# A change to a kernel

A Trainium2 kernel in Tile for eight cores. Each change is traced through the code before it is run; then its result is given, and at the end why.

## The inputs

From the reference program:

~~~python
D_MODEL = 1024
BATCH = 1
SEQ = 1024
DEPTH = 1
SB_HEADS = 8
SB_HEAD_DIM = 64
SB_WIDTH = SB_HEADS * SB_HEAD_DIM
SB_QBLOCK = 128
DN_HEADS = 8
DN_KEY_DIM = 64
DN_VAL_DIM = 128
DN_QK_WIDTH = DN_HEADS * DN_KEY_DIM
DN_V_WIDTH = DN_HEADS * DN_VAL_DIM
DN_CONV_CH = 2 * DN_QK_WIDTH + DN_V_WIDTH
DN_CONV_WIDTH = 4
DN_CHUNK = 64
D_FF = 2816
FFN_CONV_WIDTH = 3
NORM_EPS = 1e-6
L2_EPS = 1e-6
IN_SIZES = (3 * SB_WIDTH, DN_CONV_CH, DN_V_WIDTH, DN_HEADS, DN_HEADS, 2 * D_MODEL)
IN_WIDTH = int(sum(IN_SIZES))
IN_SPLITS = tuple(int(s) for s in np.cumsum(IN_SIZES)[:-1])
kernel_name = "hybrid_stickbreak_gdn_convffn_block"
_drawn_inputs = setup_float32
def setup_float32(seed: int = 0) -> dict:
    key = jax.random.key(0)
    ks = jax.random.split(key, 24)
    f32 = jnp.float32
    nrm = lambda k, shape, fan_in: jax.random.normal(k, shape, f32) * (fan_in ** -0.5)
    gain = lambda k, shape: 1.0 + 0.02 * jax.random.normal(k, shape, f32)
    x = jax.random.normal(ks[0], (BATCH, SEQ, D_MODEL), f32)
    c = jax.random.normal(ks[1], (BATCH, D_MODEL), f32)
    w_ada = nrm(ks[2], (DEPTH, D_MODEL, 6 * D_MODEL), D_MODEL)
    b_ada = 0.02 * jax.random.normal(ks[3], (DEPTH, 6 * D_MODEL), f32)
    norm1_w = gain(ks[4], (DEPTH, D_MODEL))
    w_in = nrm(ks[5], (DEPTH, D_MODEL, IN_WIDTH), D_MODEL)
    dn_conv_w = nrm(ks[6], (DEPTH, DN_CONV_WIDTH, DN_CONV_CH), DN_CONV_WIDTH)
    dn_A_log = jnp.log(jax.random.uniform(ks[7], (DEPTH, DN_HEADS), f32, 1.0, 16.0))
    dt = jnp.exp(jax.random.uniform(ks[8], (DEPTH, DN_HEADS), f32, jnp.log(0.001), jnp.log(0.1)))
    dn_dt_bias = dt + jnp.log(-jnp.expm1(-dt))
    dn_norm_w = gain(ks[9], (DEPTH, DN_VAL_DIM))
    w_proj_sb = nrm(ks[10], (DEPTH, SB_WIDTH, D_MODEL), SB_WIDTH)
    w_proj_dn = nrm(ks[11], (DEPTH, DN_V_WIDTH, D_MODEL), DN_V_WIDTH)
    w_out = nrm(ks[12], (DEPTH, D_MODEL, D_MODEL), D_MODEL)
    norm2_w = gain(ks[13], (DEPTH, D_MODEL))
    w_ffn_in = nrm(ks[14], (DEPTH, D_MODEL, 2 * D_FF), D_MODEL)
    ffn_conv_w = nrm(ks[15], (DEPTH, FFN_CONV_WIDTH, 2 * D_FF), FFN_CONV_WIDTH)
    ffn_conv_b = 0.02 * jax.random.normal(ks[16], (DEPTH, 2 * D_FF), f32)
    w_ffn_out = nrm(ks[17], (DEPTH, D_FF, D_MODEL), D_FF)
    final_norm_w = gain(ks[18], (D_MODEL,))
    return {"x": x, "c": c, "w_ada": w_ada, "b_ada": b_ada, "norm1_w": norm1_w, "w_in": w_in,
            "dn_conv_w": dn_conv_w, "dn_A_log": dn_A_log, "dn_dt_bias": dn_dt_bias,
            "dn_norm_w": dn_norm_w, "w_proj_sb": w_proj_sb, "w_proj_dn": w_proj_dn, "w_out": w_out,
            "norm2_w": norm2_w, "w_ffn_in": w_ffn_in, "ffn_conv_w": ffn_conv_w,
            "ffn_conv_b": ffn_conv_b, "w_ffn_out": w_ffn_out, "final_norm_w": final_norm_w}
def setup_float32(seed=0):
    import zlib
    import numpy as np
    out = dict(_drawn_inputs(seed))
    spreads = {}
    factors = {'norm1_w': 4.805,
     'dn_norm_w': 8.0,
     'norm2_w': 12.351,
     'ffn_conv_b': 15.165,
     'final_norm_w': 8.489}
    for name, (base, spread) in spreads.items():
        noise = np.random.default_rng([zlib.crc32(name.encode()), seed]).standard_normal(out[name].shape)
        drawn = base * np.exp(spread * noise) if base else spread * noise
        out[name] = __import__('jax').numpy.asarray(drawn.astype(out[name].dtype))
    for name, factor in factors.items():
        out[name] = (out[name] * factor).astype(out[name].dtype)
    return out
def setup_inputs():
    return {k: jnp.asarray(v).astype(jnp.bfloat16) for k, v in setup_float32(0).items()}
~~~

## The kernel

This version passes the check below. Parts that the changes do not touch are left out, as marked.

~~~python
import numpy as np
import concourse.bass as bass
from concourse import mybir
from concourse.libnrt import PhysicalAddress
from concourse.replica_groups import get_dma_mask_from_physical, logical_to_physical_core_id
BF = mybir.dt.bfloat16
F32 = mybir.dt.float32
F32R = mybir.dt.float32r
I32 = mybir.dt.int32
ALU = mybir.AluOpType
ACT = mybir.ActivationFunctionType
AX = mybir.AxisListType
RG = [list(range(8))]
ALLAX = ("core_a", "core_b", "hbm")
NEG = -1.0e30
DBG = None
def input_shard_spec():
    return {
        "c": (None, ALLAX),
        "w_ada": (None, ALLAX, None),
        "dn_A_log": (None, ALLAX),
        "dn_dt_bias": (None, ALLAX),
    }
def _consts():
    p = np.arange(128)[:, None]
    f = np.arange(128)[None, :]
    same = (p // 64) == (f // 64)
    c = {}
# ... lines 29 to 37 left out
    c["nM2"] = np.where(((p // 64) == (f // 64)) & (p // 32 > f // 32), -1.0, 0.0)
    bfc = np.concatenate([c[k] for k in BFC], axis=1)
    fc = {}
    fc["TT"] = np.where(same & (p <= f), 1.0, 0.0)
# ... lines 42 to 44 left out
    fc["CB"] = (p >= 64) * np.ones((1, 128))
    f32c = np.concatenate([fc[k] for k in FC], axis=1)
    return bfc.astype(np.float32), f32c.astype(np.float32)
SLOT = {'AT': 0, 'A1': 1, 'N1': 8, 'N2': 9, 'IAT': 2, 'A2': 3, 'A2T': 4, 'P1T': 5, 'A4': 0, 'A4T': 1, 'P2T': 2, 'A8': 3, 'X0T': 4, 'X0': 5, 'Y1': 0, 'X1T': 1, 'X1': 2, 'Y2': 3}
BFC = ["ident", "sbmask", "negU", "negones", "decmask", "nbd16T", "nbd16", "nM1", "nM2"]
FC = ["TT", "BO", "nBO", "CA", "CB"]
def kernel(tc, ins, outs):
    import ml_dtypes
    nc = tc.nc
    V, S, G, T, SP = nc.vector, nc.scalar, nc.gpsimd, nc.tensor, nc.sync
    pid = nc.partition_id()
    bfc_np, f32c_np = _consts()
    bft = nc.inline_tensor(bfc_np.astype(ml_dtypes.bfloat16), name="bf_consts")
    f32t = nc.inline_tensor(f32c_np, name="f32_consts")
    with tc.sbuf_pool(name="sb", bufs=1) as sb, \
            tc.psum_pool(name="pa", bufs=2) as psA, \
            tc.psum_pool(name="pg", bufs=4) as psG, \
            tc.psum_pool(name="pb", bufs=2) as psB:
        cur = [sb]
        def t(name, shape, dt=BF, tag=None, pool=None):
            return (pool or cur[0]).tile(shape, dt, name=name, tag=tag or name)
        pools = {"A": psA, "G": psG, "B": psB}
        rot = [0]
        def p1(shape=(128, 512), dt=F32, k="G"):
            if k in "*+":
                k = ("GAGB" if k == "*" else "GGBGBG")[rot[0] % (4 if k == "*" else 6)]
                rot[0] += 1
            return pools[k].tile(list(shape), dt, name="p" + k, tag="p" + k)
        def nosync(later, earlier):
            tc.add_manual_dep(later.ins if hasattr(later, "ins") else later, (earlier.ins if hasattr(earlier, "ins") else earlier).name,
                              mybir.DependencyInfo(mybir.DependencyClass.NoSync, mybir.DependencyReason.DATA), reason="order")
        def warm(n, src):
            pp = p1(k="A")
            for _ in range(n):
                T.matmul(pp[:], lhsT=ident, rhs=src, start=True, stop=True)
        def tt(eng, out, a, b, op):
            return eng.tensor_tensor(out, a, b, op=op)
        def rsqrt(name, x, n, scale, eps):
            a = t(name + "_a", [128, n], F32)
            ah = t(name + "_h", [128, n], F32)
            y = t(name + "_y", [128, n], F32)
            w = t(name + "_w", [128, n], F32)
            V.tensor_scalar(a[:], x, float(scale), float(eps), op0=ALU.mult, op1=ALU.add)
            V.tensor_scalar(y[:].bitcast(I32), a[:].bitcast(I32), 1, None, op0=ALU.logical_shift_right)
            V.tensor_scalar(ah[:], a[:], -0.5, None, op0=ALU.mult)
            V.tensor_scalar(y[:].bitcast(I32), y[:].bitcast(I32), -1.0, float(0x5F3759DF), op0=ALU.mult, op1=ALU.add)
            for _ in range(2):
                if n == 1:
                    V.scalar_tensor_tensor(w[:], y[:], ah[:], y[:], op0=ALU.mult, op1=ALU.mult)
                else:
                    tt(V, w[:], y[:], y[:], ALU.mult)
                    tt(V, w[:], w[:], ah[:], ALU.mult)
                V.scalar_tensor_tensor(y[:], w[:], 1.5, y[:], op0=ALU.add, op1=ALU.mult)
            return y
        def exchange(out, in_, **pat):
            with tc.collective(replica_groups=RG, shared_outs=[out], sems=1) as cc:
                (recv,) = cc.sems
                inc = cc.remote_dma_broadcast_einops(out, in_, remote_sem=recv, **pat)
                cc.wait_inc(recv, inc, acquire=[out])
        cvec = t("cvec", [128, 1])
        SP.dma_start(out=cvec[:], in_=ins["c"][0, :].unsqueeze(1))
# ... lines 106 to 108 left out
        S.dma_start(out=wada[:, 0:2048], in_=ins["w_ada"][0, :, 0:2048])
        cb = t("cb", [128, len(BFC) * 128])
        S.dma_start(out=cb[:, 0:128], in_=bft[:, 0:128])
        C = {k: cb[:, i * 128:(i + 1) * 128] for i, k in enumerate(BFC)}
# ... lines 113 to 117 left out
        G.dma_start(out=rows[0:48, :], in_=ins["b_ada"][0].rearrange("(b p) -> b p", p=128))
        G.dma_start(out=rows[48:56, :], in_=ins["norm1_w"][0].rearrange("(b p) -> b p", p=128))
        G.dma_start(out=rows[56:64, :], in_=ins["norm2_w"][0].rearrange("(b p) -> b p", p=128))
        G.dma_start(out=rows[64:68, 0:64], in_=cw[:, bass.ds(pid * 64, 64)])
        G.dma_start(out=rows[64:68, 64:128], in_=cw[:, bass.ds(pid * 64 + 512, 64)])
        G.dma_start(out=rows[68:72, :], in_=cw[:, bass.ds(pid * 128 + 1024, 128)])
        fc = t("fc", [128, len(FC) * 128], F32)
        F = {k: fc[:, i * 128:(i + 1) * 128] for i, k in enumerate(FC)}
# ... lines 126 to 132 left out
        gated = [SP.dma_start(out=wba[:], in_=wi[:, :, 4608:4624])]
        SP.dma_start(out=wgqk[:, :, 0:64], in_=wi[:, :, bass.ds(pid * 64 + 1536, 64)])
        SP.dma_start(out=wgqk[:, :, 64:128], in_=wi[:, :, bass.ds(pid * 64 + 2048, 64)])
        SP.dma_start(out=wgv[:], in_=wi[:, :, bass.ds(pid * 128 + 2560, 128)])
        SP.dma_start(out=adt[:, 0:1], in_=ins["dn_A_log"][0:1, 0:1].partition_broadcast(128))
        SP.dma_start(out=adt[:, 1:2], in_=ins["dn_dt_bias"][0:1, 0:1].partition_broadcast(128))
        SP.dma_start(out=cb[:, 128:], in_=bft[:, 128:])
        SP.dma_start(out=fc[:], in_=f32t[:])
        SP.dma_start(out=wtok[:, :, 0:128], in_=wi[:, :, bass.ds(pid * 128 + 4624, 128)])
        SP.dma_start(out=wtok[:, :, 128:256], in_=wi[:, :, bass.ds(pid * 128 + 5648, 128)])
        SP.dma_start(out=wtok[:, :, 256:384], in_=wi[:, :, bass.ds(pid * 128 + 3584, 128)])
        SP.dma_start(out=wtok[:, :, 384:448], in_=wi[:, :, bass.ds(pid * 64 + 1024, 64)])
        SP.dma_start(out=wsqk[:, :, 0:64], in_=wi[:, :, bass.ds(pid * 64, 64)])
        SP.dma_start(out=wsqk[:, :, 64:128], in_=wi[:, :, bass.ds(pid * 64 + 512, 64)])
        dnw = t("dnw", [128, 128])
        dnwh = t("dnwh", [128, 128])
# ... lines 149 to 165 left out
        cth = t("cth", [128, 1], F32)
        S.activation(cth[:], cvec[:], ACT.Tanh, scale=0.5)
        V.scalar_tensor_tensor(cact[:], cth[:], 1.0, cvec[:], op0=ALU.add, op1=ALU.mult)
        mod = t("mod", [128, 48], F32)
        def mod_send(part, b0, b1):
            n = b1 - b0
            mp = p1((128, n), k="B")
            for b in range(b0, b1):
                T.matmul(mp[:, b - b0:b - b0 + 1], lhsT=wada[:, b * 128:(b + 1) * 128], rhs=cact[:], start=True, stop=True)
            msend = t(f"msend{part}", [128, n], F32)
            V.tensor_scalar(msend[:], mp[:], 0.5, None, op0=ALU.mult)
            mrecv = t(f"mrecv{part}", [128, 8, n], F32, tag=None if part == 0 else "inv0_0")
            exchange(mrecv[:], msend[:], repeat="R p b -> S p R b")
            return mrecv
        def mod_sum(mrecv, b0, b1):
            V.tensor_reduce(mod[:, b0:b1], mrecv[:].rearrange("p r b -> p b r"), axis=AX.X, op=ALU.add)
            tt(V, mod[:, b0:b1], mod[:, b0:b1], bada[:, b0:b1], ALU.add)
        ssq = t("ssq", [128, 8], F32)
        sq_s = t("sq_s", [128, 1024], tag="xown")
        sq_v = t("sq_v", [128, 1024], tag="fnw")
        xn = xall
        hT = t("hT", [128, 8, 1024], tag="bigB")
# ... lines 188 to 199 left out
        mrecv0 = mod_send(0, 0, 16)
        def squares(half):
            r = []
            for i in range(4):
                tl = half * 4 + i
                if i % 2 == 0:
                    S.activation(sq_s[:], xall[:, tl, :], ACT.Square, accum_out=ssq[:, tl:tl + 1])
                else:
                    r.append(V.tensor_tensor_reduce(sq_v[:], xall[:, tl, :], xall[:, tl, :], 1.0, 0.0, ALU.mult, ALU.add, ssq[:, tl:tl + 1]))
            return r
        def normalize(half):
            rst = rsqrt(f"rst{half}", ssq[:, half * 4:half * 4 + 4], 4, 1.0 / 1024, 1e-6)
            for i in range(4):
                tl = half * 4 + i
                V.tensor_scalar(xn[:, tl, :], xall[:, tl, :], rst[:, i:i + 1], None, op0=ALU.mult)
        def transposes(half):
            for k in range(8):
                tp = p1((128, 512), BF, k="*")
                for i in range(4):
                    T.transpose(tp[:, i * 128:(i + 1) * 128], xn[:, half * 4 + i, k * 128:(k + 1) * 128], ident)
                dst = hT[:, k, half * 512:(half + 1) * 512]
                if k % 2 == 0 or k == 3:
                    V.tensor_scalar(dst, tp[:], sc1[:, k:k + 1], sh1[:, k:k + 1], op0=ALU.mult, op1=ALU.add)
                else:
                    S.activation(dst, tp[:], ACT.Identity, bias=sh1[:, k:k + 1], scale=sc1[:, k:k + 1])
        with tc.manual_schedule(engines={mybir.EngineType.DVE, mybir.EngineType.PE}):
            q0 = squares(0)
            normalize(0)
# ... lines 228 to 236 left out
            sc1 = t("sc1", [128, 8], F32)
            V.scalar_tensor_tensor(sc1[:], mod[:, 8:16], 1.0, n1w, op0=ALU.add, op1=ALU.mult)
            sh1 = mod[:, 0:8]
            transposes(0)
            transposes(1)
        gate = q0[-1]
        for d in gated:
            tc.add_manual_dep(d.ins if hasattr(d, "ins") else d, (gate.ins if hasattr(gate, "ins") else gate).name,
                              mybir.DependencyInfo(mybir.DependencyClass.Sync, mybir.DependencyReason.DATA), reason="order")
        for j in range(8):
            G.tensor_scalar(dnd[:, j, :], ident, dconv[:, j:j + 1], 0.5, op0=ALU.mult, op1=ALU.mult)
        def projT(half, dst_fn, w, kk="G"):
            pp = p1(k=kk)
            for k in range(8):
                T.matmul(pp[:], lhsT=w[:, k, :], rhs=hT[:, k, half * 512:(half + 1) * 512], start=(k == 0), stop=(k == 7))
            dst_fn(half, pp)
        for half in range(2):
# ... lines 254 to 258 left out
            V.tensor_copy(ba[:, half * 4:half * 4 + 4, :], bp[:])
            for which, w in enumerate((wgqk, wgv)):
                pre, post, cth = pres[which], posts[which], cths[which]
                def ev(half, pp, pre=pre):
                    S.activation(pre[:, 3 + half * 512:3 + (half + 1) * 512], pp[:], ACT.Copy)
                projT(half, ev, w)
                cs = slice(half * 512, (half + 1) * 512)
                pp = p1()
                for tap in range(4):
                    T.matmul(pp[:], lhsT=dnd[:, which * 4 + tap, :], rhs=pre[:, tap + half * 512:tap + half * 512 + 512], start=(tap == 0), stop=(tap == 3))
                act_tanh.append(S.activation(cth[:, cs], pp[:], ACT.Tanh))
                V.scalar_tensor_tensor(post[:, cs], cth[:, cs], 1.0, pp[:], op0=ALU.add, op1=ALU.mult)
        gcat = posts
        mod_sum(mod_send(1, 16, 48), 16, 48)
        sc2 = t("sc2", [128, 8], F32, pool=sb)
        V.scalar_tensor_tensor(sc2[:], mod[:, 32:40], 1.0, n2w, op0=ALU.add, op1=ALU.mult)
        sh2 = mod[:, 24:32]
        fvec = []
# ... lines 277 to 282 left out
        wf = ins["w_ffn_in"][0].rearrange("(k p) (g n) -> p k g n", p=128, g=2)
        wfc = [None] * 11
        def load_chunk(c, tile, ap):
            wfc[c] = ap
            for g in range(2):
                ld.append(SP.dma_start(out=ap[:, :, g, :], in_=wf[:, :, g, c * 256:(c + 1) * 256]))
        V.tensor_scalar(dnwh[:], dnw[:], 0.5, None, op0=ALU.mult)
        zsil = t("zsil", [128, 8, 128])
        grecv = t("grecv", [128, 8, 256], pool=sb)
        bsel = t("bsel", [128, 8], F32)
        asel = t("asel", [128, 8], F32)
        V.tensor_copy(bsel[:], ba[:, :, bass.ds(pid, 1)].rearrange("p t o -> p (t o)"))
        V.tensor_copy(asel[:], ba[:, :, bass.ds(pid + 8, 1)].rearrange("p t o -> p (t o)"))
        beta = t("beta", [128, 8], F32)
        act_tanh.append(S.activation(beta[:], bsel[:], ACT.Tanh, scale=0.5))
        V.tensor_scalar(beta[:], beta[:], 0.5, 0.5, op0=ALU.mult, op1=ALU.add)
        adf = t("adf", [128, 2], F32)
        V.tensor_copy(adf[:], adt[:])
# ... lines 301 to 314 left out
        V.tensor_copy(gc[:], gp[:])
        tt(V, gc[:, 8:16], gc[:, 8:16], gc[:, 0:8], ALU.subtract)
        eg = t("eg", [128, 32], F32)
        S.activation(eg[:], gc[:], ACT.Exp)
        egc, ekd = eg[:, 0:8], eg[:, 8:16]
        TG = t("TG", [128, 8, 128], F32, tag="TG")
        tt(G, TG[:], F["TT"].unsqueeze(1).to_broadcast([128, 8, 128]), g[:].unsqueeze(2).to_broadcast([128, 8, 128]), ALU.mult)
        decT = t("decT", [128, 8, 128])
        for hf in range(2):
# ... lines 324 to 335 left out
        for hf in range(2):
            act_tanh.append(S.activation(pq[:, hf * 512:hf * 512 + 512], gcat[0][:, hf * 512:hf * 512 + 512], ACT.Square))
            for i in range(4):
                tl = hf * 4 + i
                T.matmul(ssn_ps[:, tl * 2:tl * 2 + 2], lhsT=pq[:, tl * 128:tl * 128 + 128], rhs=sel[:], start=True, stop=True, skip_group_check=True)
        qk = t("qk", [128, 8, 128])
        vv = t("vv", [128, 8, 128])
        for src, dst in ((gcat[0], qk), (gcat[1], vv)):
            for hf in range(2):
                tp = p1((128, 512), BF)
                for i in range(4):
                    tl = hf * 4 + i
                    T.transpose(tp[:, i * 128:(i + 1) * 128], src[:, tl * 128:(tl + 1) * 128], ident)
                V.tensor_copy(dst[:, hf * 4:hf * 4 + 4, :], tp[:].rearrange("p (t c) -> p t c", t=4))
        rn = rsqrt("rn", ssn_ps[:], 16, 1.0, 1e-6)
        rnv = rn[:].rearrange("p (t h) -> p t h", h=2)
        def bc(ap, n=64):
            return ap.unsqueeze(2).to_broadcast([128, 8, n])
        qn = t("qn", [128, 8, 64])
# ... lines 355 to 358 left out
        R = t("R", [128, 8, 192], tag="R0")
        rq8 = t("rq8", [128, 8], F32)
        V.tensor_scalar(rq8[:], rnv[:, :, 0], 0.125, None, op0=ALU.mult)
        negbe = t("negbe", [128, 8], F32)
        V.scalar_tensor_tensor(negbe[:], egc, -1.0, beta[:], op0=ALU.mult, op1=ALU.mult)
        tt(V, kn[:], qk[:, :, 64:128], rnv[:, :, 1:2].to_broadcast([128, 8, 64]), ALU.mult)
        tt(V, qn[:], qk[:, :, 0:64], bc(rq8[:]), ALU.mult)
        tt(V, kb[:], kn[:], bc(beta[:]), ALU.mult)
        tt(G, R[:, :, 0:128], vv[:], bc(beta[:], 128), ALU.mult)
        tt(G, R[:, :, 128:192], kn[:], bc(negbe[:]), ALU.mult)
        tt(G, kd[:], kn[:], bc(ekd), ALU.mult)
        tt(G, qe[:], qn[:], bc(egc), ALU.mult)
        knT = t("knT", [64, 1024], tag="pre0")
        kbT = t("kbT", [64, 1024], tag="pre1")
        qnT = t("qnT", [64, 1024], tag="post0")
        for src, dst in ((kn, knT), (kb, kbT), (qn, qnT)):
            tp = p1((64, 1024), BF)
            for i in range(8):
                T.transpose(tp[:, i * 128:(i + 1) * 128], src[:, i, :], ident)
            V.tensor_copy(dst[:], tp[:])
        aT = t("aT", [128, 8, 128])
        LT = t("LT", [128, 8, 128], tag="post1")
        for hf in range(2):
            for rhs, dst in ((kbT, LT), (qnT, aT)):
                pp = p1()
                for i in range(4):
                    sl = slice((hf * 4 + i) * 128, (hf * 4 + i + 1) * 128)
                    T.matmul(pp[:, i * 128:(i + 1) * 128], lhsT=knT[:, sl], rhs=rhs[:, sl], start=True, stop=True, skip_group_check=True)
                tt(V, dst[:, hf * 4:hf * 4 + 4, :], pp[:].rearrange("p (t i) -> p t i", t=4), decT[:, hf * 4:hf * 4 + 4, :], ALU.mult)
        def m4(k):
            return C[k].unsqueeze(1).to_broadcast([128, 4, 128])
        X2T = t("X2T", [128, 8, 128], tag="qk")
        def invert(hf):
            ctr = [hf]
            def nt(name):
                return t(f"{name}_{hf}", [128, 4, 128], tag=f"inv{SLOT[name]}_{hf}")
            def mm4(lhs, rhs, plus=None):
                pp = p1()
                if plus is not None:
                    T.matmul(pp[:], lhsT=ident, rhs=plus[:], start=True, stop=False, skip_group_check=True)
                for i in range(4):
                    T.matmul(pp[:, i * 128:(i + 1) * 128], lhsT=lhs[:, i, :], rhs=rhs[:, i, :], start=plus is None, stop=True, skip_group_check=True)
                return pp
            def v4(pp):
                return pp[:].rearrange("p (t i) -> p t i", t=4)
            def ev(dst, pp):
                ctr[0] += 1
                if ctr[0] % 2:
                    V.tensor_copy(dst[:], v4(pp))
                else:
                    S.activation(dst[:], v4(pp), ACT.Copy)
                return dst
            def tr4(src):
                pp = p1((128, 512), BF)
                for i in range(4):
                    T.transpose(pp[:, i * 128:(i + 1) * 128], src[:, i, :], ident)
                return pp
            LTh = LT[:, hf * 4:hf * 4 + 4, :]
            AT = nt("AT")
            tt(V, AT[:], LTh, m4("nbd16T"), ALU.mult)
            lp = tr4(LTh)
            A1, N1, N2 = nt("A1"), nt("N1"), nt("N2")
            tt(V, A1[:], v4(lp), m4("nbd16"), ALU.mult)
            tt(V, N1[:], v4(lp), m4("nM1"), ALU.mult)
            tt(V, N2[:], v4(lp), m4("nM2"), ALU.mult)
            IAT = nt("IAT")
            tt(G, IAT[:], AT[:], m4("ident"), ALU.add)
            yield
            A2 = ev(nt("A2"), mm4(AT, A1))
# ... lines 428 to 463 left out
        EI = t("EI", [64, 16, 64], tag="qk2")
        tt(G, EI[:], ident[0:64, 0:64].unsqueeze(1).to_broadcast([64, 16, 64]),
           eg[0:64, 16:32].unsqueeze(2).to_broadcast([64, 16, 64]), ALU.mult)
        MT = t("MT", [128, 16, 64], tag="vv")
        G.memset(MT[64:128], 0.0)
        Bc = t("Bc", [64, 16, 128], tag="TG")
        for c in range(2):
            rs = slice(c * 64, c * 64 + 64)
            pp = p1((64, 8, 64))
            for tl in range(8):
                T.matmul(pp[:, tl, :], lhsT=uw[rs, tl, 128:192], rhs=kd[rs, tl, :], start=True, stop=True, skip_group_check=True)
            tt(V, MT[0:64, c * 8:c * 8 + 8, :], pp[:], EI[:, c * 8:c * 8 + 8, :], ALU.add)
            for hf in range(2):
                pp = p1((64, 4, 128))
                for i in range(4):
                    T.matmul(pp[:, i, :], lhsT=kd[rs, hf * 4 + i, :], rhs=uw[rs, hf * 4 + i, 0:128], start=True, stop=True, skip_group_check=True)
                S.activation(Bc[:, c * 8 + hf * 4:c * 8 + hf * 4 + 4, :], pp[:], ACT.Copy)
        QT = t("QT", [64, 8, 128], tag="decT")
        for hf in range(2):
# ... lines 483 to 491 left out
        for n in range(15):
            ix = (n % 2) * 8 + n // 2
            if n == 0:
                V.tensor_copy(St[0:64, 1, :], Bc[:, 0, :])
            else:
                pp = p1((64, 128))
                T.matmul(pp[:], lhsT=MT[:, ix, :], rhs=St[:, n, :], start=True, stop=True)
                tt(V, St[0:64, n + 1, :], pp[:], Bc[:, ix, :], ALU.add)
        zeros = t("zeros", [128, 128])
        G.memset(zeros[:], 0.0)
# ... lines 502 to 504 left out
        G.memset(kT[64:128, :], 0.0)
        def evs(half, pp):
            V.tensor_copy(qT[:, half * 512:(half + 1) * 512], pp[:])
            V.tensor_scalar(kT[0:64, half * 512:(half + 1) * 512], pp[64:128, :], 0.125, None, op0=ALU.mult)
        for half in range(2):
            projT(half, evs, wsqk, "A")
# ... lines 511 to 514 left out
        At = [t(f"am{j}", [128, 1024 - 128 * j]) for j in range(8)]
        def units():
            for half in range(2):
                for j in reversed(range(4 * half + 4)):
                    lo = max(128 * j, 512 * half)
                    hi = 512 * half + 512
                    yield half, j, lo, hi, (128 * j >= 512 * half)
# ... lines 522 to 535 left out
        for tl in range(8):
# ... lines 537 to 539 left out
            zth = t(f"zth{tl % 2}", [128, 128])
            tok_act.append(S.activation(gates[:, tl, :], pp[:, 0:256], ACT.Tanh, scale=0.5))
            tok_act.append(S.activation(zth[:], pp[:, 256:384], ACT.Tanh, scale=0.5))
            V.scalar_tensor_tensor(zsil[:, tl, :], zth[:], 1.0, pp[:, 256:384], op0=ALU.add, op1=ALU.mult)
            V.tensor_copy(vsb[:, tl, :], pp[:, 384:448])
            tt(G, zsil[:, tl, :], zsil[:, tl, :], dnwh[:], ALU.mult)
        for a in tok_act:
            for b in sb_soft:
# ... lines 548 to 551 left out
        for hf in range(2):
            op = p1()
            T.matmul(op[:], lhsT=zeros[:], rhs=cb[:, 0:512], start=True, stop=False, skip_group_check=True)
            for i in range(4):
                tl = hf * 4 + i
                T.matmul(op[:, i * 128:(i + 1) * 128], lhsT=aT[:, tl, :], rhs=uw[:, tl, 0:128], start=False, stop=False, skip_group_check=True)
                for c0 in (0, 64):
                    T.matmul(op[c0:c0 + 64, i * 128:(i + 1) * 128], lhsT=QT[:, tl, c0:c0 + 64], rhs=St[0:64, tl * 2 + c0 // 64, :],
                             start=False, stop=(c0 == 64), skip_group_check=True)
            for i in range(4):
                S.activation(osq[:, i, :], op[:, i * 128:(i + 1) * 128], ACT.Square, accum_out=sso[:, hf * 4 + i:hf * 4 + i + 1])
            ro = rsqrt(f"ro{hf}", sso[:, hf * 4:hf * 4 + 4], 4, 1.0 / 128, 1e-6)
            for i in range(4):
                tl = hf * 4 + i
                V.scalar_tensor_tensor(ob[:, tl, :], op[:, i * 128:(i + 1) * 128], ro[:, i:i + 1], zsil[:, tl, :], op0=ALU.mult, op1=ALU.mult)
        obT = t("obT", [128, 1024], tag="pre0")
        for hf in range(2):
# ... lines 569 to 571 left out
            if hf == 0:
                V.tensor_copy(obT[:, hf * 512:(hf + 1) * 512], tp[:])
            else:
                S.activation(obT[:, hf * 512:(hf + 1) * 512], tp[:], ACT.Copy)
        obr = t("obr", [128, 8, 128], tag="wsqk", pool=sb)
        exchange(obr[:], obT[:].rearrange("p (s t) -> p s t", s=8), rearrange="R p S t -> S p R t")
        ld = []
        for nm, c0 in (("bigC", 0), ("bigB", 2)):
            w2 = t("wf_" + nm, [128, 2, 8, 2, 256], tag=nm, pool=sb)
            for i in range(2):
                load_chunk(c0 + i, w2, w2[:, i])
        w1 = t("wf_mid", [128, 8, 2, 256], tag="wmid", pool=sb)
        load_chunk(4, w1, w1)
        fnw = t("fnw", [128, 1024], tag="fnw", pool=sb)
        SP.dma_start(out=fnw[:], in_=ins["final_norm_w"][:].partition_broadcast(128))
        xown = t("xown", [128, 1024], tag="xown", pool=sb)
        SP.dma_start(out=xown[:], in_=ins["x"][0][bass.ds(pid * 128, 128), :])
        def bcast_rows(name, col0, scale):
            gm = t(name + "_m", [128, 8, 128], tag="sfx2")
            G.tensor_scalar(gm[:], mod[:, col0:col0 + 8].unsqueeze(2).to_broadcast([128, 8, 128]), scale, 1.0, op0=ALU.mult, op1=ALU.mult)
            out = t(name, [128, 1024], pool=sb)
            for hf in range(2):
                pp = p1(k="A")
                for i in range(4):
                    T.matmul(pp[:, i * 128:(i + 1) * 128], lhsT=gm[:, hf * 4 + i, :], rhs=ident, start=True, stop=True, skip_group_check=True)
                S.activation(out[:, hf * 512:(hf + 1) * 512], pp[:], ACT.Copy)
            return out
        G1 = bcast_rows("G1", 16, 0.5)
        G2 = bcast_rows("G2", 40, 1.0)
        for r in range(8):
            tt(G, wout[:, r, :], wout[:, r, :], G1[:], ALU.mult)
        sfx = {}
        for half in range(2):
            jmax = 4 * half + 4
            base = 512 * half
            prev = None
            for j in reversed(range(jmax - 1)):
                lo, l1 = max(128 * j, base), max(128 * (j + 1), base)
                nxt = SPt[j + 1][:, l1 - 128 * (j + 1):base + 512 - 128 * (j + 1)]
                if prev is None:
                    sfx[half, j] = (nxt, l1)
                else:
                    acc = t(f"sfx{half}{j}", [128, 512], F32R, tag=f"sfx{j % 3}")
                    p_ap, p_lo = prev
                    if p_lo > l1:
                        V.tensor_copy(acc[:, l1 - base:p_lo - base], SPt[j + 1][:, l1 - 128 * (j + 1):p_lo - 128 * (j + 1)])
                    tt(V, acc[:, p_lo - base:512], p_ap, SPt[j + 1][:, p_lo - 128 * (j + 1):base + 512 - 128 * (j + 1)], ALU.add)
                    sfx[half, j] = (acc[:, l1 - base:512], l1)
                prev = sfx[half, j]
        first_exp = None
        for half, j, lo, hi, diag in units():
            jmax = 4 * half + 4
# ... lines 624 to 641 left out
                T.matmul(pp[:, lo:512], lhsT=vsb[:, j, :], rhs=At[j][:, 512 * half + lo - 128 * j:512 * half + 512 - 128 * j], start=(j == 0), stop=(j == n - 1), skip_group_check=True)
            V.tensor_copy(oaT[:, half * 512:(half + 1) * 512], pp[:])
        oar = t("oar", [64, 8, 128], tag="wgqk", pool=sb)
        exchange(oar[:], oaT[:].rearrange("p (s t) -> p s t", s=8), rearrange="R p S t -> S p R t")
        oar2 = t("oar2", [128, 4, 128], pool=sb)
        V.tensor_copy(oar2[0:64], oar[:, 0:4, :])
        oar_done = V.tensor_copy(oar2[64:128], oar[:, 4:8, :])
        mid_cm.__exit__(None, None, None)
        post_cm = tc.sbuf_pool(name="post", bufs=1, reuse_waits="tile")
        cur[0] = post_cm.__enter__()
        big = [t(f"wfp{i}", [128, 2, 8, 2, 256]) for i in range(3)]
        for i in range(3):
            for q in range(2):
                load_chunk(5 + 2 * i + q, big[i], big[i][:, q])
        for d in ld[-12:-4]:
            tc.add_manual_dep(d.ins if hasattr(d, "ins") else d, (oar_done.ins if hasattr(oar_done, "ins") else oar_done).name,
                              mybir.DependencyInfo(mybir.DependencyClass.Sync, mybir.DependencyReason.DATA), reason="order")
        late = ld[-4:]
        wo = ins["w_ffn_out"][0].rearrange("(r p) d -> p r d", p=128)
        wfoD = t("wfoD", [128, 2, 1024])
        x1 = t("x1", [128, 1024], F32)
        pab = [[p1(k="*") for _ in range(2)] for _ in range(2)]
        mab = [[t(f"mab{a}{hf}", [128, 4, 128]) for hf in range(2)] for a in range(2)]
        def branch(a, src, w, n):
            for hf in range(2):
                pp = pab[a][hf]
                for r in range(n):
                    T.matmul(pp[:], lhsT=src[:, r, :], rhs=w[:, r, hf * 512:(hf + 1) * 512], start=(r == 0), stop=(r == n - 1))
                V.scalar_tensor_tensor(mab[a][hf][:], grecv[:, hf * 4:hf * 4 + 4, a * 128:a * 128 + 128], 1.0, pp[:].rearrange("p (r c) -> p r c", r=4), op0=ALU.add, op1=ALU.mult)
        branch(1, obr, wpdn, 8)
        branch(0, oar2, wpsb, 4)
        mgT = t("mgT", [128, 8, 128])
        for hf in range(2):
            tp = p1(k="*")
            for i in range(4):
                for a in (1, 0):
                    T.matmul(tp[:, i * 128:(i + 1) * 128], lhsT=mab[a][hf][:, i, :], rhs=ident, start=(a == 1), stop=(a == 0), skip_group_check=True)
            if hf == 0:
                V.tensor_copy(mgT[:, hf * 4:hf * 4 + 4, :], tp[:].rearrange("p (k c) -> p k c", k=4))
            else:
                S.activation(mgT[:, hf * 4:hf * 4 + 4, :], tp[:].rearrange("p (k c) -> p k c", k=4), ACT.Copy)
        sq_s = t("sq2", [128, 1024])
        ss2 = t("ss2", [128, 2], F32)
        px = [p1(k="A") for hf in range(2)]
        for hf in range(2):
            cs = slice(hf * 512, (hf + 1) * 512)
            T.matmul(px[hf][:], lhsT=ident, rhs=xown[:, cs], start=True, stop=False)
        for hf in range(2):
            cs = slice(hf * 512, (hf + 1) * 512)
            for k in range(8):
                T.matmul(px[hf][:], lhsT=mgT[:, k, :], rhs=wout[:, k, cs], start=False, stop=(k == 7))
            S.activation(sq_s[:, cs], px[hf][:], ACT.Square, accum_out=ss2[:, hf:hf + 1])
            V.tensor_copy(x1[:, cs], px[hf][:])
        warm(9, mgT[:, 4:8, :])
        sld = t("sld", [128, 2], F32)
        S.activation(sld[:], ss2[:], ACT.Silu)
        s2 = t("s2", [128, 1], F32)
        tt(V, s2[:], ss2[:, 0:1], ss2[:, 1:2], ALU.add)
        r2 = rsqrt("r2", s2[:], 1, 1.0 / 1024, 1e-6)
        xn2 = t("xn2", [128, 1024])
        for hf in range(2):
            cs = slice(hf * 512, (hf + 1) * 512)
            if hf == 0:
                V.tensor_scalar(xn2[:, cs], x1[:, cs], r2[:], None, op0=ALU.mult)
            else:
                S.activation(xn2[:, cs], x1[:, cs], ACT.Copy, scale=r2[:])
        h2x = t("h2x", [128, 8, 130])
        hlast = t("hlast", [128, 8, 2])
        hrecv = t("hrecv", [128, 9, 16])
        G.memset(hrecv[:, 0, :], 0.0)
        for hf in range(2):
            tp = p1((128, 512), BF, k="*")
            for i in range(4):
                k = hf * 4 + i
                T.transpose(tp[:, i * 128:(i + 1) * 128], xn2[:, k * 128:(k + 1) * 128], ident)
            for i in range(4):
                k = hf * 4 + i
                if hf == 0:
                    V.tensor_scalar(h2x[:, k, 2:130], tp[:, i * 128:(i + 1) * 128], sc2[:, k:k + 1], sh2[:, k:k + 1], op0=ALU.mult, op1=ALU.add)
                else:
                    S.activation(h2x[:, k, 2:130], tp[:, i * 128:(i + 1) * 128], ACT.Identity, bias=sh2[:, k:k + 1], scale=sc2[:, k:k + 1])
        warm(14, h2x[:, 4:8, 2:130])
        hl = V.tensor_copy(hlast[:], h2x[:, :, 128:130])
        exchange(hrecv[:, 1:9, :], hlast[:].rearrange("p k t -> p (k t)"), repeat="R p b -> S p R b")
        V.tensor_copy(h2x[:, :, 0:2], hrecv[:, bass.ds(pid, 1), :].rearrange("p o (k t) -> p (o k) t", k=8))
        wfoA = t("wfoA", [128, 8, 1024], tag="wpdn", pool=sb)
        wfoB = t("wfoB", [128, 8, 1024], tag="bigA", pool=sb)
        wfoC = t("wfoC", [128, 4, 1024], tag="wpsb", pool=sb)
        wfo = [wfoA[:, r, :] for r in range(8)] + [wfoC[:, r, :] for r in range(4)] + [wfoB[:, r, :] for r in range(8)] + [wfoD[:, r, :] for r in range(2)]
        late.append(SP.dma_start(out=wfoA[:], in_=wo[:, 0:8, :]))
        late.append(SP.dma_start(out=wfoC[:], in_=wo[:, 8:12, :]))
        late.append(SP.dma_start(out=wfoB[:], in_=wo[:, 12:20, :]))
        late.append(SP.dma_start(out=wfoD[:], in_=wo[:, 20:22, :]))
        for d in late:
            tc.add_manual_dep(d.ins if hasattr(d, "ins") else d, (hl.ins if hasattr(hl, "ins") else hl).name,
                              mybir.DependencyInfo(mybir.DependencyClass.Sync, mybir.DependencyReason.DATA), reason="order")
        ut = t("ut", [128, 22, 128])
        for m in range(22):
            w = wfc[m // 2]
            ms = slice((m % 2) * 128, (m % 2) * 128 + 128)
            pp = p1((128, 2, 130), k="+")
            cv = []
            for g in range(2):
                for k in range(8):
                    T.matmul(pp[:, g, :], lhsT=w[:, k, g, ms], rhs=h2x[:, k, :], start=(k == 0), stop=(k == 7), skip_group_check=True)
                b = g * 22 + m
                c = t(f"cv{g}_{m % 3}", [128, 128], F32)
                S.activation(c[:], pp[:, g, 2:130], ACT.Identity, bias=fvec[1][:, 44 + b:45 + b], scale=fvec[1][:, b:b + 1])
                V.scalar_tensor_tensor(c[:], pp[:, g, 1:129], fvec[0][:, 44 + b:45 + b], c[:], op0=ALU.mult, op1=ALU.add)
                V.scalar_tensor_tensor(c[:], pp[:, g, 0:128], fvec[0][:, b:b + 1], c[:], op0=ALU.mult, op1=ALU.add)
                cv.append(c)
            sg = t(f"sg{m % 3}", [128, 128], F32)
            S.activation(sg[:], cv[0][:], ACT.Silu)
            tt(G, ut[:, m, :], sg[:], cv[1][:], ALU.mult)
        y = t("y", [128, 1024], F32)
        yf = t("yf", [128, 1024], F32)
        ss3 = t("ss3", [128, 3], F32)
        yall = t("yall", [128, 7, 1024], tag="wfp0")
        G.memset(yall[:], 0.0)
        for q, (c0, c1) in enumerate(((0, 512), (512, 768), (768, 1024))):
            cs = slice(c0, c1)
            pp = p1(k="A")
            n = c1 - c0
            for m in range(22):
                T.matmul(pp[:, 0:n], lhsT=ut[:, m, :], rhs=wfo[m][:, cs], start=(m == 0), stop=(m == 21))
            tt(V, y[:, cs], pp[:, 0:n], G2[:, cs], ALU.mult)
            tt(V, y[:, cs], y[:, cs], x1[:, cs], ALU.add)
            S.activation(sq_s[:, cs], y[:, cs], ACT.Square, accum_out=ss3[:, q:q + 1])
            tt(V, yf[:, cs], y[:, cs], fnw[:, cs], ALU.mult)
        s3 = t("s3", [128, 1], F32)
        V.tensor_reduce(s3[:], ss3[:], axis=AX.X, op=ALU.add)
        r3 = rsqrt("r3", s3[:], 1, 1.0 / 1024, 1e-6)
        yo = t("yo", [128, 1024])
        V.tensor_scalar(yo[:, 0:640], yf[:, 0:640], r3[:], None, op0=ALU.mult)
        S.activation(yo[:, 640:1024], yf[:, 640:1024], ACT.Copy, scale=r3[:])
        with tc.collective(replica_groups=RG, shared_outs=[yall[:]], sems=1) as cc:
            (recv,) = cc.sems
            for arm in tc.SwitchCoreId([mybir.EngineType.Pool]):
                rank = arm.logical % 8
                phys = [logical_to_physical_core_id(arm.logical - rank + r, arm.node_id_4) for r in range(8)]
                if rank:
                    to = PhysicalAddress.from_phys(phys[0], node_id=arm.node_id_4)
                    cc.remote_dma(yall[:, rank - 1, :], yo[:], remote_sem=recv, pid=to.pnc, routing_id=to.rid,
                                  dma_engine_mask=get_dma_mask_from_physical(phys[rank], phys[0]))
                else:
                    cc.wait_entry_barrier(synchronizes=[yall[:]])
                    inc = sum(get_dma_mask_from_physical(phys[r], phys[0]).bit_count() for r in range(1, 8))
                    cc.wait_inc(recv, inc, acquire=[yall[:]])
        orow = outs[0][0].rearrange("(r p) d -> p r d", p=128)
        nc.sync.dma_start(out=orow[:, 0, :], in_=yo[:])
        nc.sync.dma_start(out=orow[:, 1:8, :], in_=yall[:])
        if DBG is not None:
            DBG(locals())
        post_cm.__exit__(None, None, None)
~~~

## The check

Each version is built for the chip and then run in the instruction-level simulator with its race detector on. The run must end, and the outputs must be finite and agree with the reference within bounds. A version can fail by a data race, a semaphore race, a deadlock, NaN or inf, wrong values, a read of memory that it has not written, or a refusal by the build. The simulator fills memory that was never written with NaN and refuses most reads of bytes that still belong to an earlier tile. Tile gives a tile its slot at its first write; tiles of one tag take their slots in the order in which the code first writes them, while other ready work may be reordered; a deadlock over slots is found when the kernel is built.

## Change 1, to the kernel above

~~~diff
--- before.py
+++ after.py
@@ -757,7 +757,6 @@
         yf = t("yf", [128, 1024], F32)
         ss3 = t("ss3", [128, 3], F32)
         yall = t("yall", [128, 7, 1024], tag="wfp0")
-        G.memset(yall[:], 0.0)
         for q, (c0, c1) in enumerate(((0, 512), (512, 768), (768, 1024))):
             cs = slice(c0, c1)
             pp = p1(k="A")
~~~

### Trace

1. The single hunk deletes `G.memset(yall[:], 0.0)`. It touches one SBUF tile, `yall` [128, 7, 1024] BF, tag "wfp0", in the `post` pool with bufs=1. No PSUM bank, semaphore call or index changes in the text.

2. Slot sizes. `big[0]` is `t("wfp0", [128, 2, 8, 2, 256])`, which is 8192 bf16 elements or 16384 bytes per partition. `yall` is 7168 elements or 14336 bytes. The slot is sized to the larger tile, so space is unchanged.

3. Who owned the slot before? `load_chunk(5 + 2 * i + q, big[i], big[i][:, q])` with i=0 puts chunks 5 and 6 in `wfp0`. With `w = wfc[m // 2]`, the matmuls for m=10 to 13 read it. After m=13 nothing reads `big[0]`, so the slot can be released. The deleted memset was the first write of `yall`, and thus the point where the slot changed hands on every core.

4. What writes `yall` now? The loop over q writes `y`, `yf`, `sq_s` and `ss3`, never `yall`. The remaining mentions are `shared_outs=[yall[:]]`, `cc.remote_dma(yall[:, rank - 1, :], yo[:], ...)`, `wait_entry_barrier(synchronizes=[yall[:]])`, `acquire=[yall[:]]` and the final store.

5. Can a tile be introduced by a collective with no local write? `exchange(obr[:], ...)` does so: `obr` has tag "wsqk", is named in `shared_outs`, and has no memset. There, however, every core receives all eight slices through the broadcast, so every byte is filled on every core. The slot question is therefore not where the two cases differ; the filling is.

6. Run the arms by hand. Rank 1: `to` is built from `phys[0]`, so 1024 elements of `yo` go to `yall[:, 0, :]` on core 0. Rank 4 fills `yall[:, 3, :]` on core 0, and rank 7 fills `yall[:, 6, :]` on core 0. Indices 0 to 6 are covered exactly once. Rank 0 sends nothing and waits for the increments of r=1 to 7. On core 0 all 7 slices are therefore written before the acquire.

7. Could an arriving slice land on core 0 while its matmuls m=10 to 13 still read the weights? A fast peer could finish early. Core 0's side names `yall` in `shared_outs` and in `wait_entry_barrier(synchronizes=[yall[:]])`, the handshake declared for those bytes. How the builder attaches the slot's release to it is not in the printed code, and no fault is claimed from it.

8. Now cores 1 to 7. Every destination is `phys[0]`, so no remote write reaches `yall` on any of them. Their arm contains no wait or acquire on `yall` and no local write either. With the memset present they held zeros; without it, nothing of `yall` is ever written there.

9. Is `yall` read on those cores? The lines after the switch are `nc.sync.dma_start(out=orow[:, 0, :], in_=yo[:])` and `nc.sync.dma_start(out=orow[:, 1:8, :], in_=yall[:])`. Both stand outside `tc.SwitchCoreId` and under no rank test, so all eight cores issue them. On core 1 the second store reads 14336 bytes per partition that no instruction wrote under the name `yall`.

10. What lies in those bytes? The first 14336 of the 16384 bytes of `big[0]`: all of chunk 5 (8192 bytes) and 6144 bytes of chunk 6. They are finite bf16 weights of an earlier tile, so NaN is not the natural first symptom. The simulator refuses a read of bytes that still belong to an earlier tile; if the slot's turnover counted them as fresh instead, the read would be of memory never written. Both give the same class.

11. Could the store be harmless because only core 0's output counts? The read itself is refused before any comparison of values, so the use made of the other cores' rows does not close this.

12. Neighbours and waits. In the code the memset sat between the last `tt(G, ut[:, m, :], ...)` and the collective. `ut` is read through Tile's own dependencies, so it loses nothing. The memset's own waits were those for the release of `big[0]`, considered in step 7.

13. Weighing. The unwritten read on cores 1 to 7 happens on every schedule, since no order of instructions supplies a writer. An early overwrite on core 0 is at most possible and rests on unseen builder behaviour; a builder refusal of a tile without a local write is less likely because `obr` is introduced likewise. The forecast is a read of bytes still holding the earlier tile, at the final store from `yall`.

Verdict before the run: it reads memory that it has not written, or goes out of bounds (chance of passing: 7 in 100).

### Result

The version read memory that it had not written, or went out of bounds.

~~~text
concourse.bass_interp.WorkerFailure: Worker process crashed during simulation: 2 (exit code 1), 5 (exit code 1), 8 (exit code 1)
Worker 2 raised RuntimeError: Attempt to read data for sbuf tensor yall_2390 (id: 292) accessed memory that's potentially conflicting with
- wfp0_1591 (line 65, id: 197)
(The other workers' errors are in this exception's `raised`, and on stderr.)
~~~

## Trying a fix

Steps 8 to 10 found it. Worker 2's message names yall_2390 as the tensor read and wfp0_1591 as the earlier tile still in those bytes. Every core issues the final store, so ranks other than 0 need a source that they have written; only rank 0 may read yall.

~~~diff
--- before.py
+++ after.py
@@ -789,5 +789,9 @@
         orow = outs[0][0].rearrange("(r p) d -> p r d", p=128)
         nc.sync.dma_start(out=orow[:, 0, :], in_=yo[:])
-        nc.sync.dma_start(out=orow[:, 1:8, :], in_=yall[:])
+        for arm in tc.SwitchCoreId([mybir.EngineType.Pool]):
+            if arm.logical % 8:
+                G.dma_start(out=orow[:, 1:8, :], in_=yo[:].unsqueeze(1).to_broadcast([128, 7, 1024]))
+            else:
+                G.dma_start(out=orow[:, 1:8, :], in_=yall[:])
         if DBG is not None:
             DBG(locals())
~~~

Rank 0 alone reads yall, after the join and the acquire; its seven slices are all received. The other ranks fill the same output rows with finite copies of yo, whose source may repeat in a DMA. Risks are a second core switch outside the collective, a refused broadcast source, an expectation of zeros on ranks 1 to 7, and an unordered takeover of the wfp0 slot on core 0 that the first fault hid. The obr precedent makes the last less likely. Chance of passing: 72 in 100.

The patched version passed the check.

The run confirms that no core of the patched version reads `yall` unwritten, and that the check accepts copies of `yo` in rows 1 to 7 on the other ranks. It was not run on a chip. The patch cures the fault and keeps the deletion whole. It gives up the zeros in those rows and the single store on the Sync queue, and adds a second core switch. The printed `exchange` calls fill every slice that they name on every core, so nothing else printed needs mending.

## Why change 1 failed

The deciding rule, a refused read of bytes that still belong to an earlier tile, comes from the check's description. Before the change `G.memset(yall[:], 0.0)` protected these lines: it took the slot over on every core and gave ranks 1 to 7 defined zeros to store.

On a chip (not run) ranks 1 to 7 would store leftover weights. Whether their outputs are used, and whether core 0's slot is still guarded against an early slice, the printed code does not settle.

The trace in hindsight. Steps 8 to 10 decided it, and the message settles the choice that step 10 left open: the bytes counted as an earlier tile's.

Step 6 is false in "Rank 0 sends nothing and waits for the increments": `cc.wait_inc` here executes nothing and holds no engine; later accesses to `yall` wait. The failing version's store comes after the join and waits for the largest count over the arms: core 0's is earned by arrivals, while the join pads the other ranks up to it, so their store waits for no data. The coverage of indices 0 to 6 stands.

Step 7's early arrival on core 0 rested on unseen builder behaviour. The patched version also has no local write of `yall`, and its run reported no fault there; that is one simulated run, not a reading of the builder.

To carry over. When a memset of a collective's receive buffer is removed, list the writers of that buffer on each rank: in a gather to one core, the other ranks may have none and still run the shared store.
